# A change to a kernel

A Trainium2 kernel in Tile. Each change is traced through the code before it is run; then its result is given, and at the end why.

## The inputs

From the reference program:

~~~python
D_MODEL = 1024
BATCH = 1
SEQ = 512
DEPTH = 2
N_MIXERS = 4
HEAD_DIM = 64
N_HEADS_GROUP = D_MODEL // (N_MIXERS * HEAD_DIM)
GROUP_WIDTH = N_HEADS_GROUP * HEAD_DIM
MIX_WIDTH = N_MIXERS * GROUP_WIDTH
Q_BLK = 128
GRID_W = 64
NA_ROWS = 8
NA_COLS = 16
DIFF_QK_DIM = HEAD_DIM // 2
DIL_PATTERNS = ((128, 1), (512, 4), (2048, 16))
MLA_Q_RANK = D_MODEL // 4
MLA_KV_RANK = D_MODEL // 8
MLA_NOPE = HEAD_DIM
MLA_ROPE = HEAD_DIM // 2
MLA_V = HEAD_DIM
ROPE_THETA = 10000.0
T5_BUCKETS = 32
T5_MAX_DIST = 1024
T5_HEADS = 2 * N_HEADS_GROUP
D_FF = ((8 * D_MODEL + 3 * 256 - 1) // (3 * 256)) * 256
IN_WIDTH = 9 * GROUP_WIDTH + MLA_Q_RANK + MLA_KV_RANK + MLA_ROPE
EPS = 1e-6
kernel_name = 'hybrid_parallel_heads_encoder'
_drawn_inputs = setup_inputs
def setup_inputs(seed: int = 0) -> dict:
    key = jax.random.key(seed)
    ks = jax.random.split(key, 17)
    H = N_HEADS_GROUP
    def nrm(k, shape, scale):
        return jax.random.normal(k, shape, jnp.float32) * scale
    return {
        'x': nrm(ks[0], (BATCH, SEQ, D_MODEL), 1.0),
        'attn_norm': 1.0 + nrm(ks[1], (DEPTH, D_MODEL), 0.05),
        'w_in': nrm(ks[2], (DEPTH, D_MODEL, IN_WIDTH), D_MODEL ** -0.5),
        'na_rpb': nrm(ks[3], (DEPTH, H, 2 * NA_ROWS - 1, 2 * NA_COLS - 1), 0.1),
        'diff_lambda': nrm(ks[4], (DEPTH, 4, DIFF_QK_DIM), 0.1),
        'diff_subln': 1.0 + nrm(ks[5], (DEPTH, HEAD_DIM), 0.05),
        'mla_q_norm': 1.0 + nrm(ks[6], (DEPTH, MLA_Q_RANK), 0.05),
        'w_uq': nrm(ks[7], (DEPTH, MLA_Q_RANK, H * (MLA_NOPE + MLA_ROPE)), MLA_Q_RANK ** -0.5),
        'mla_kv_norm': 1.0 + nrm(ks[8], (DEPTH, MLA_KV_RANK), 0.05),
        'w_ukv': nrm(ks[9], (DEPTH, MLA_KV_RANK, H * (MLA_NOPE + MLA_V)), MLA_KV_RANK ** -0.5),
        't5_table': nrm(ks[10], (T5_BUCKETS, T5_HEADS), 0.1),
        'w_o': nrm(ks[11], (DEPTH, MIX_WIDTH, D_MODEL), MIX_WIDTH ** -0.5),
        'ffn_norm': 1.0 + nrm(ks[12], (DEPTH, D_MODEL), 0.05),
        'w_gate': nrm(ks[13], (DEPTH, D_MODEL, D_FF), D_MODEL ** -0.5),
        'w_up': nrm(ks[14], (DEPTH, D_MODEL, D_FF), D_MODEL ** -0.5),
        'w_down': nrm(ks[15], (DEPTH, D_FF, D_MODEL), D_FF ** -0.5),
        'final_norm': 1.0 + nrm(ks[16], (D_MODEL,), 0.05),
    }
def setup_inputs(seed=0):
    import zlib
    import numpy as np
    out = dict(_drawn_inputs(seed))
    spreads = {}
    factors = {'na_rpb': 5.962, 'mla_q_norm': 8.0, 'mla_kv_norm': 8.0}
    for name, (base, spread) in spreads.items():
        noise = np.random.default_rng([zlib.crc32(name.encode()), seed]).standard_normal(out[name].shape)
        drawn = base * np.exp(spread * noise) if base else spread * noise
        out[name] = __import__('jax').numpy.asarray(drawn.astype(out[name].dtype))
    for name, factor in factors.items():
        out[name] = (out[name] * factor).astype(out[name].dtype)
    return out
~~~

## The kernel

This version passes the check below. Parts that the changes do not touch are left out, as marked.

~~~python
import math
from contextlib import ExitStack
import numpy as np
import concourse.bass as bass
import concourse.tile as tile
from concourse import mybir
from concourse.masks import make_identity
from concourse._compat import with_exitstack
F32 = mybir.dt.float32
F32R = mybir.dt.float32r
AF = mybir.ActivationFunctionType
ALU = mybir.AluOpType
AX = mybir.AxisListType
PSUM = bass.MemoryType.PSUM
P = 128
D = 1024
S = 512
NL = 2
KD = D // P
DFF = 2816
KF = DFF // P
EPS = 1e-6
BIG = 3.0e38
SLAB = 1024
SEL0, SEL1 = 576, 640
# ... lines 26 to 32 stand in the diff
N_IN = 21
@with_exitstack
def tile_encoder(ctx, tc, xT, gains, lamv, w_in, w_kr, w_uq, w_ukv, w_o0, w_o1, w_o2, w_gu, w_dn,
                 t5, na_in, na_ed, onehot, crow, rope, sel, na_mask, na_emask, out):
    nc = tc.nc
    pool = lambda name, **k: ctx.enter_context(tc.tile_pool(name=name, bufs=1, **k))
    cst = pool("cst")
    wts = pool("wts")
    ps = pool("ps", space=PSUM)
    drm = pool("drm", space=bass.MemoryType.DRAM)
    def acc_bank(nm):
        return ps.tile([P, 512], F32, tag="acc", name=nm, bufs=2)
    def stat_bank(nm):
        return ps.tile([P, 512], F32, tag="sm", name=nm, bufs=1)
    def wide(nm, dt=F32):
        return cst.tile([P, 2, S], dt, tag="h", name=nm, bufs=12)
    def res_tiles(nm):
        made = {}
        def at(k):
# ... lines 52 to 54 left out
        return at
    x = res_tiles("in")
    for k in range(KD):
        nc.sync.dma_start(x(k), xT[:, k, :])
    gn = cst.tile([P, G_N], F32, name="gn")
    nc.sync.dma_start(gn, gains)
# ... lines 61 to 70 left out
    def slab(src, n, lo_eng, nm):
        raw = wts.tile([P, SLAB], F32, tag="raw", name=f"raw_{nm}", bufs=3)
        nc.sync.dma_start(raw[:, :n], src)
        hi = wts.tile([P, SLAB], F32R, tag="whi", name=f"whi_{nm}", bufs=2)
        lo = wts.tile([P, SLAB], F32R, tag="wlo", name=f"wlo_{nm}", bufs=2)
        nc.scalar.copy(hi[:, :n], raw[:, :n])
        step = 512 if lo_eng is nc.gpsimd else SLAB
        for c in range(0, n, step):
            c = slice(c, min(n, c + step))
            lo_eng.tensor_tensor(lo[:, c], raw[:, c], hi[:, c].bitcast(F32), op=ALU.subtract)
        return hi, lo
    def split(hi, lo, src, hi_eng=None):
        nc.scalar.copy(hi, src)
        nc.vector.tensor_tensor(lo, src, hi.bitcast(F32), op=ALU.subtract)
    def dense_steps(pt, w, xs, wcol, first=True, last=True):
        whi, wlo = w
        nk = len(xs)
        for k in range(nk):
            nc.tensor.matmul(pt, whi[:, k, wcol], xs[k][:, 0, :], start=first and k == 0, stop=False)
            yield 1.0
            nc.tensor.matmul(pt, whi[:, k, wcol], xs[k][:, 1, :], start=False, stop=False)
            yield 1.0
        for k in range(nk):
            nc.tensor.matmul(pt, wlo[:, k, wcol], xs[k][:, 0, :], start=False, stop=last and k == nk - 1)
            yield 1.0
    def dense(*a, **k):
        for _ in dense_steps(*a, **k):
            pass
    def norm_inputs(x, gcol, nm):
        hs = []
        acc = cst.tile([P, S], F32, tag="ssq", name=f"ssq_{nm}", bufs=1)
        for k in range(KD):
# ... lines 103 to 107 left out
            hs.append(h)
        for k in range(KD):
# ... lines 110 to 112 left out
                sq = cst.tile([P, S], F32, tag="sq", name=f"sq_{nm}{k}", bufs=2)
                nc.scalar.activation(sq, x(k), AF.Square)
                nc.gpsimd.tensor_tensor(acc, acc, sq, op=ALU.add)
        return hs, acc
    def rms_column(sums, n, nm):
        pt = stat_bank(f"ms_{nm}")
        for c in range(4):
            for i, t in enumerate(sums):
                nc.tensor.matmul(pt[:, c : c + 1], t[:, c * P : (c + 1) * P], ones[:, :1],
                                 start=i == 0, stop=i == len(sums) - 1)
        col = cst.tile([P, 4], F32, tag="col", name=f"col_{nm}", bufs=4)
        nc.vector.tensor_scalar(col, pt[:, :4], 1.0 / n, EPS, op0=ALU.mult, op1=ALU.add)
        r = cst.tile([P, 4], F32, tag="rcol", name=f"rcol_{nm}", bufs=4)
        nc.gpsimd.tensor_tensor(r, col, mhalf[:, :4], op=ALU.pow)
        return r
    def rms_rows(r, nm):
        dg = cst.tile([P, 4, P], F32, tag="ssq", name=f"dg_{nm}", bufs=1)
# ... lines 130 to 136 left out
    def inv_rms(sums, n, nm):
        r = rms_column(sums, n, nm)
        return r, rms_rows(r, nm)
    hs, ssq = norm_inputs(x, G_ATT, "a0")
    selr = []
    for i, n in enumerate((SEL0, SEL1)):
        t = wts.tile([P, SLAB], F32, tag="raw", name=f"raw_sel{i}", bufs=3)
# ... lines 144 to 146 left out
        selr.append(d)
# ... lines 148 to 157 left out
    nc.sync.dma_start(tab, t5)
    oh = wts.tile([32, SLAB], F32, tag="raw", name="oh", bufs=3)
    nc.sync.dma_start(oh, onehot)
    cr = wts.tile([8, SLAB], F32, tag="raw", name="cr", bufs=3)
    nc.sync.dma_start(cr, crow)
    xd = drm.tile([P, KD, S], F32, name="xd")
    tb = drm.tile([8, SLAB], F32, name="tb")
    def distance_table():
        for i in range(2):
            pt = stat_bank(f"t5_{i}")
            c = slice(i * 512, (i + 1) * 512)
            nc.tensor.matmul(pt[:8], tab, oh[:, c], start=True, stop=True)
            tbs = cst.tile([8, 512], F32, tag="sq", name=f"tbs{i}", bufs=2)
            nc.vector.scalar_tensor_tensor(tbs, pt[:8], -1.0, cr[:, c], op0=ALU.mult, op1=ALU.add)
            nc.sync.dma_start(tb[:, c], tbs)
    lv = wts.tile([P, NL, 4, 32], F32, tag="raw", name="lv", bufs=3)
    nc.sync.dma_start(lv, lamv.partition_broadcast(P))
    nlam = []
    for l in range(NL):
# ... lines 177 to 185 left out
        nc.vector.tensor_tensor(nl, le[:, 1:2], le[:, 0:1], op=ALU.subtract)
        nc.vector.tensor_scalar(nl, nl, -init, None, op0=ALU.add)
        nlam.append(nl)
    def attention(l, xsrc, x, hs, ssq, pl):
        k8 = lambda w, c: tuple(t.rearrange("p (k c) -> p k c", c=c) for t in w)
        ALL = slice(0, P)
        g = {}
        def st_tile(nm, dt=F32R):
# ... lines 194 to 202 stand in the diff
            t = tmp(nm)
            nc.vector.scalar_tensor_tensor(t, pt, sc, bc, op0=ALU.mult, op1=ALU.mult)
            return t
        def pair_q(qf, nm):
            q = st_tile(f"qs_{nm}")
            nc.scalar.copy(q[0:64, 0, :], qf[0:64])
            nc.scalar.copy(q[64:128, 1, :], qf[64:128])
            nc.vector.tensor_tensor(q[64:128, 0, :], qf[0:64], q[0:64, 0, :].bitcast(F32), op=ALU.subtract)
            nc.vector.tensor_tensor(q[0:64, 1, :], qf[64:128], q[64:128, 1, :].bitcast(F32), op=ALU.subtract)
            return q
        def pair_k(kf, nm):
            ks = []
            for h in range(2):
                k = st_tile(f"ks_{nm}{h}")
                a, b = slice(64 * h, 64 * h + 64), slice(64 - 64 * h, 128 - 64 * h)
                nc.scalar.copy(k[a, 0, :], kf[a])
                nc.scalar.copy(k[b, 0, :], kf[a])
                nc.vector.tensor_tensor(k[a, 1, :], kf[a], k[a, 0, :].bitcast(F32), op=ALU.subtract)
                nc.gpsimd.tensor_tensor(k[b, 1, :], kf[a], k[a, 0, :].bitcast(F32), op=ALU.subtract)
                ks.append(k)
            return ks
        def v_tile(nm):
            return pl.tile([P, 4, 4, 2, 64], F32R, tag="v", name=f"v_{nm}{l}", bufs=2)
        def v_split(v, c, src, scale):
            sv = src.rearrange("p (h d) -> p h d", h=4)
            for a in range(2):
                h = slice(a, 4, 2)
# ... lines 230 to 232 left out
        def v_tokens(lhs, rhs, nk, col, nm):
            v = g[f"v{nm}"] = v_tile(nm)
            pts = [acc_bank(f"v_{nm}{l}{i}") for i in range(2)]
            for k0 in range(0, nk, 4):
                for c in range(4):
                    o = pts[c // 2][:, (c % 2) * 256 : (c % 2) * 256 + 256]
                    t = slice(c * P, (c + 1) * P)
                    for k in range(k0, min(nk, k0 + 4)):
                        whi, wlo = rhs(k)
                        for i, (a, b) in enumerate(((0, whi), (0, wlo), (1, whi))):
                            nc.tensor.matmul(o, lhs[k][:, a, t], b, start=c % 2 == 0 and k == 0 and i == 0,
                                             stop=c % 2 == 1 and k == nk - 1 and i == 2, skip_group_check=True)
# ... lines 245 to 267 stand in the diff
        def p_latent(i, nm):
            pt = yield from in_tile(IN_D + i, nm)
            f = g[nm] = tmp(nm)
            nc.vector.tensor_tensor(f, pt, g["rb"], op=ALU.mult)
            sq = g["sq", nm] = cst.tile([P, S], F32, tag="sq", name=f"sq{nm}_{l}", bufs=2)
            nc.scalar.activation(sq, f, AF.Square)
        def normed(s, g0, nm):
            t = wide(f"cn_{nm}_{l}", F32R)
# ... lines 276 to 280 left out
        def p_qnorm():
            g["fqc"] = rms_column([g["sq", "cq0"], g["sq", "cq1"]], 256, f"q{l}")
            g["cn"] = [normed(g[f"cq{i}"], G_MQ + 2 * l + i, f"q{i}") for i in range(2)]
            yield 1.0
        def p_qnorm_rows():
            g["fq"] = rms_rows(g["fqc"], f"q{l}")
            yield 4.0
        def p_knorm():
            g["fkc"] = rms_column([g["sq", "ckv"]], 128, f"kv{l}")
            g["kn"] = [normed(g["ckv"], G_MKV + l, "k")]
            yield 0.5
        def p_knorm_rows():
            g["fk"] = rms_rows(g["fkc"], f"kv{l}")
            yield 4.0
        def rope_tile(nm):
            t = wts.tile([P, 2, S], F32, tag="raw", name=f"rope{nm}_{l}", bufs=3)
            nc.sync.dma_start(t, rope)
            return t
        def p_rope_key():
            rt = rope_tile("k")
            w = k8(slab(w_kr[l], 512, nc.gpsimd, f"kr{l}"), 64)
            pt = acc_bank(f"kr{l}")
            yield from dense_steps(pt[:64], w, hs, slice(0, 64))
            ka, kb = tmp("kra"), tmp("krb")
            nc.vector.tensor_tensor(ka[:32], pt[0:32], rt[0:32, 0, :], op=ALU.mult)
            nc.vector.tensor_tensor(kb[:32], pt[32:64], rt[32:64, 1, :], op=ALU.mult)
            nc.vector.tensor_tensor(ka[:32], ka[:32], kb[:32], op=ALU.add)
            nc.vector.tensor_tensor(ka[:32], ka[:32], g["rb"][:32], op=ALU.mult)
            kr = g["kr"] = pl.tile([P, S], F32R, tag="kr", name=f"krs_{l}", bufs=1)
            nc.scalar.copy(kr[0:32], ka[0:32])
            nc.scalar.copy(kr[64:96], ka[0:32])
            nc.vector.tensor_tensor(kr[32:64], ka[0:32], kr[0:32].bitcast(F32), op=ALU.subtract)
            nc.vector.tensor_tensor(kr[96:128], ka[0:32], kr[0:32].bitcast(F32), op=ALU.subtract)
        DSC = -(96.0 ** -0.5)
        def p_rope_query():
            g["wq"] = k8(slab(w_uq[l], SLAB, nc.gpsimd, f"uq{l}"), 512)
            g["wk"] = k8(slab(w_ukv[l], 512, nc.gpsimd, f"ukv{l}"), 512)
            rt = rope_tile("q")
            ra, rb = tmp("ra"), tmp("rb")
            for i, t in enumerate((ra, rb)):
                pt = acc_bank(f"ur{i}{l}")
                yield from dense_steps(pt, g["wq"], g["cn"], slice((2 + i) * P, (3 + i) * P))
                nc.vector.scalar_tensor_tensor(t, pt, DSC, rt[:, i, :], op0=ALU.mult, op1=ALU.mult)
            nc.vector.tensor_tensor(ra, ra, rb, op=ALU.add)
# ... lines 325 to 337 stand in the diff
            if hh == 0:
                g["qr", p] = st_tile(f"qr{p}")
            pt = stat_bank(f"qr{p}{hh}{l}")
            spread(pt, 2 * p + hh, 0, g["rn"])
            nc.scalar.copy(g["qr", p][:, hh, :], pt)
            yield 2.0
        def p_c(p, j):
            nm = f"{'qk'[j]}c{p}"
            pt = yield from in_tile(IN_C + 2 + 2 * p + j, nm)
            f = scaled(pt, (-0.125, 1.0)[j], g["rb"], nm)
            g["qk"[j] + "c", p] = (pair_q, pair_k)[j](f, f"c{p}")
        def p_aq(p):
            pt = yield from in_tile(IN_A + 2 + 2 * p, f"qa{p}")
            f = tmp(f"qa{p}")
            nc.vector.tensor_tensor(q3(f), blk3(pt), blk3(g["rb"]), op=ALU.mult)
            nc.vector.tensor_tensor(qe(f), edge(pt), edge(g["rb"]), op=ALU.mult)
            g["qa", p] = pair_q(f, f"a{p}")
        def p_ak(p):
            pt = yield from in_tile(IN_A + 3 + 2 * p, f"ka{p}")
            g["ka", p] = pair_k(scaled(pt, -0.125, g["rb"], f"ka{p}"), f"a{p}")
        def p_av(p):
            if p == 0:
                g["va"] = v_tile("a")
            pt = yield from in_tile(IN_A + p, f"va{p}")
            f = g["vf", p] = tmp(f"va{p}")
            cols = lambda t: t.rearrange("p (r j i) -> p j r i", r=8, j=4)
            nc.vector.tensor_tensor(f.rearrange("p (j r i) -> p j r i", j=4, r=8), cols(pt), cols(g["rb"]),
                                    op=ALU.mult)
        def p_avt(p):
# ... lines 367 to 370 left out
            for a in range(2):
                h = 2 * p + a
                split(g["va"][:, :, h, a, :], g["va"][:, :, h, 1 - a, :], tv[:, :, a, :])
            yield 2.0
        def p_abias():
            raw = wts.tile([P, 4, 144], F32, tag="raw", name=f"nar_{l}", bufs=3)
            a = na_in[l]
# ... lines 378 to 380 left out
            bi = st_tile("nabi", F32).rearrange("p a (b c) -> p (a b) c", b=2).rearrange("p h (s c) -> p h s c", s=2)
# ... lines 382 to 384 left out
            rw = wts.tile([P, 4, 8, 24], F32, tag="raw", name=f"naw_{l}", bufs=3)
            a = na_ed[l]
# ... lines 387 to 390 left out
            be = st_tile("nabe", F32).rearrange("p a (b c) -> p (a b) c", b=2).rearrange("p h (s c) -> p h s c", s=2)
# ... lines 392 to 395 left out
            yield 0.0
        def p_out(part, ms, kts, first):
            kts = [mix[k] for k in kts]
            nk = len(kts)
            w = slab((w_o0, w_o1, w_o2)[part][l][:, ms[0] * nk * P : (ms[-1] + 1) * nk * P], SLAB, nc.gpsimd,
                     f"wo{part}{ms[0]}{l}")
            w = tuple(t.rearrange("p (m k c) -> p m k c", m=len(ms), k=nk) for t in w)
            for i, m in enumerate(ms):
                pt = acc_bank(f"wo{part}{m}{l}")
                yield from dense_steps(pt, (w[0][:, i], w[1][:, i]), kts, ALL)
                if first:
                    xi = cst.tile([P, S], F32, tag="sq", name=f"xi{m}_{l}", bufs=2)
                    nc.sync.dma_start(xi, xsrc[:, m, :])
                    nc.vector.tensor_tensor(x(m), xi, pt, op=ALU.add)
                else:
                    nc.vector.tensor_tensor(x(m), x(m), pt, op=ALU.add)
        mix = {}
        def mix_tile(m, p):
            if (m, p) not in mix:
                mix[m, p] = pl.tile([P, 2, S], F32R, tag="mix", name=f"mix{m}{p}_{l}", bufs=4)
            return mix[m, p]
        def small(tag, nm):
            return pl.tile([P, 1], F32, tag=tag, name=f"{tag}_{nm}", bufs=8)
        def soft(e, sc, bias, nm):
            mx, den, rd = small("mx", nm), small("den", nm), small("rd", nm)
            src = sc
            if bias is None:
                nc.vector.tensor_reduce(mx, sc, axis=AX.X, op=ALU.min)
            else:
                src = e
                nc.vector.tensor_tensor_reduce(out=e, in0=sc, in1=bias, scale=1.0, scalar=BIG,
# ... lines 427 to 432 left out
        def score_bank(nm):
            return ps.tile([P, 512], F32, tag="sc", name=f"sc_{nm}", bufs=2)
        def t5_tile(h):
            if ("t5", h) not in g:
                t = g["t5", h] = pl.tile([P, 896], F32, tag="aux", name=f"t5_{h}_{l}", bufs=2)
                a = tb[h : h + 1, :]
                nc.sync.dma_start(t, bass.AP(tensor=a.tensor, offset=a.offset, ap=[[1, P], [1, 896]]))
            return g["t5", h]
        def t5_bias(h, qb):
            return t5_tile(h)[:, 511 + P * qb : P * qb - 1 if qb else None : -1]
        def s_d(p, hh, qb, nm):
            q, k, qr, kr = g["dq", p], g["dk", p][hh], g["qr", p], g["kr"]
            sc, t = score_bank(nm), slice(qb * P, (qb + 1) * P)
            nc.tensor.matmul(sc, q[:, hh, t], k[:, 0, :], start=True, stop=False)
            nc.tensor.matmul(sc, q[:, hh, t], k[:, 1, :], start=False, stop=False)
            nc.tensor.matmul(sc, qr[:, hh, t], kr, start=False, stop=True)
            e = e_tile(nm)
            rd = soft(e, sc, None, nm)
            nc.vector.tensor_scalar(e, e, rd, None, op0=ALU.mult)
            return e
        def s_c(p, hh, qb, nm):
            q, k = g["qc", p], g["kc", p][hh]
            sc, t = score_bank(nm), slice(qb * P, (qb + 1) * P)
            nc.tensor.matmul(sc, q[:, hh, t], k[:, 0, :], start=True, stop=False)
            nc.tensor.matmul(sc, q[:, hh, t], k[:, 1, :], start=False, stop=True)
            e = e_tile(nm)
            rd = soft(e, sc, t5_bias(4 + 2 * p + hh, qb), nm)
            nc.vector.tensor_scalar(e, e, rd, None, op0=ALU.mult)
            return e
        def b_stack(p, hh, k):
            c, j = divmod(k, 2)
            if j == 0:
                g["sb", p, hh, c] = st_tile(f"sb{p}{hh}{c}")
            t = g["sb", p, hh, c]
            pt = stat_bank(f"sb{p}{hh}{c}{j}{l}")
            spread(pt, 2 * hh + c, j, g["qk"[j] + "b", p])
# ... lines 469 to 472 left out
        def p_stack(p, hh, k):
            b_stack(p, hh, k)
            yield 2.0
        def s_b(p, hh, qb, nm):
            t = slice(qb * P, (qb + 1) * P)
            es, rs = [], []
            for c in range(2):
                s = g["sb", p, hh, c]
                sc = score_bank(f"{nm}{c}")
                nc.tensor.matmul(sc, s[:, 0, t], s[:, 1, :], start=True, stop=True)
                es.append(e_tile(f"{nm}{c}"))
                rs.append(soft(es[c], sc, t5_bias(2 * p + hh, qb), f"{nm}{c}"))
# ... lines 485 to 488 left out
        def fold(m, p, hh, pv):
# ... lines 490 to 492 left out
            r, o = slice(64 * hh, 64 * hh + 64), slice(64 - 64 * hh, 128 - 64 * hh)
# ... lines 494 to 496 left out
        def plain_fin(m):
            def fin(p, hh, pv):
                of = fold(m, p, hh, pv)
                if hh:
                    mt = mix_tile(m, p)
                    split(mt[:, 0, :], mt[:, 1, :], of)
                    ready.add((m, p))
            return fin
        def b_fin(p, hh, pv):
# ... lines 506 to 508 left out
            sq = pl.tile([P, S], F32, tag="ob", name=f"obs{p}_{l}", bufs=1)
            nc.scalar.activation(sq, of, AF.Square)
            def sums():
# ... lines 512 to 514 left out
                col = pl.tile([P, 8], F32, tag="bcol", name=f"obc{p}_{l}", bufs=2)
                nc.vector.tensor_scalar(col, pt[:, :8], 1.0 / 64, EPS, op0=ALU.mult, op1=ALU.add)
                rc = pl.tile([P, 8], F32, tag="bcol", name=f"obr{p}_{l}", bufs=2)
                nc.gpsimd.tensor_tensor(rc, col, mhalf, op=ALU.pow)
                g["obw", p] = pl.tile([P, 8, 64], F32, tag="ob", name=f"obw{p}_{l}", bufs=1)
                nc.vector.tensor_copy(g["obw", p], rc.unsqueeze(2).to_broadcast([P, 8, 64]))
            def rows():
# ... lines 522 to 528 left out
                split(mt[:, 0, :], mt[:, 1, :], of)
# ... lines 530 to 532 left out
        def full_unit(m, p, hh, qb, score, fin, v, need, rate):
            nm = f"{m}{p}{hh}{qb}{l}"
            qp, qq = divmod(qb, 2)
            u = {"need": need, "rate": rate}
            def S_():
                u["e"] = score(p, hh, qb, nm)
            def T_():
                if qq == 0:
                    g["pt", m] = [pl.tile([P, 4, 256], F32R, tag="PT", name=f"t{a}_{nm}", bufs=2) for a in "hl"]
                th, tl = g["pt", m]
                tp = ps.tile([P, 512], F32, tag="tp", name=f"tp_{nm}", bufs=2)
                for j in range(4):
                    nc.tensor.transpose(tp[:, j * P : (j + 1) * P], u["e"][:, j * P : (j + 1) * P], ident)
                tv = tp.rearrange("p (j q) -> p j q", j=4)
                c = slice(qq * P, (qq + 1) * P)
                split(th[:, :, c], tl[:, :, c], tv)
            def V_():
                th, tl = g["pt", m]
                if qp == 0:
                    g["pv"] = ps.tile([P, 512], F32, tag="pv", name=f"pv_{nm}", bufs=1)
                o = g["pv"][:, qp * 256 : (qp + 1) * 256]
                for j in range(4):
                    vj = g[v][:, j, 2 * p + hh].rearrange("p a d -> p (a d)")
                    nc.tensor.matmul(o, vj, th[:, j, :], start=j == 0, stop=False)
                    nc.tensor.matmul(o, vj, tl[:, j, :], start=False, stop=j == 3)
                if qp == 1:
                    fin(p, hh, g["pv"])
                    if hh:
                        ready.add(("pv", m, p))
            u.update(S=S_, T=T_, V=V_ if qq else None)
            return u
# ... lines 564 to 572 left out
        def grid_unit(p, hh, b2, need, rate):
            nm = f"0{p}{hh}{b2}{l}"
            u = {"need": need, "rate": rate}
            def S_():
                kk = g["ka", p][hh].rearrange("p t (r j i) -> p t j r i", r=8, j=4)
                sc = score_bank(nm)
                e = g["ae", p, hh, b2] = e_tile(nm)
                for bb in range(2):
                    b = 2 * b2 + bb
                    c = slice(bb * 256, (bb + 1) * 256)
                    jj = slice(b, b + 2) if b < 3 else slice(0, 4, 3)
                    lhs = g["qa", p][:, hh, b * P : (b + 1) * P]
                    nc.tensor.matmul(sc[:, c], lhs, kk[:, 0, jj], start=True, stop=False)
                    nc.tensor.matmul(sc[:, c], lhs, kk[:, 1, jj], start=False, stop=True)
                    bt = g["ab"][0 if b < 3 else 1][:, 2 * p + hh].rearrange("p s k -> p (s k)")
                    rd = soft(e[:, c], sc[:, c], bt, f"{nm}{bb}")
                    nc.vector.tensor_scalar(e[:, c], e[:, c], rd, None, op0=ALU.mult)
            def T_():
                if b2 == 0:
                    return
                ee = g["ae", p, hh, 0], g["ae", p, hh, 1]
                th, tl = g["pt", 0] = [pl.tile([P, 8, P], F32R, tag="PT", name=f"t{a}_{nm}", bufs=2) for a in "hl"]
                for h in range(2):
# ... lines 596 to 600 left out
                    hs_ = slice(4 * h, 4 * h + 4)
                    split(th[:, hs_, :].rearrange("p a b -> p (a b)"), tl[:, hs_, :].rearrange("p a b -> p (a b)"), tp)
            def V_():
# ... lines 604 to 606 left out
                outs = {0: slice(0, 4, 3), 1: slice(0, 2), 2: slice(1, 3), 3: slice(2, 4)}
                for n, j in enumerate((0, 2, 1, 3)):
                    o = pvb[:, outs[j], :]
                    vj = g["va"][:, j, 2 * p + hh].rearrange("p a d -> p (a d)")
                    for i, pp in enumerate((th, tl)):
                        nc.tensor.matmul(o, vj, pp[:, 2 * j : 2 * j + 2, :], start=n == 0 and i == 0,
                                         stop=n == 3 and i == 1, skip_group_check=True)
                of = fold(0, p, hh, pv)
                if hh:
                    mt = mix_tile(0, p)
                    for f, q in ((blk3, q3), (edge, qe)):
                        split(f(mt[:, 0, :]), f(mt[:, 1, :]), q(of))
# ... lines 619 to 624 stand in the diff
            for fn, a, key, gate in pieces:
                while any(k not in ready for k in gate):
# ... lines 627 to 674 stand in the diff
        piece(p_c, 1, 1)
        piece(p_av, 0, gate=[("pv", 3, 1)])
        piece(p_av, 1)
        piece(p_avt, 0)
        piece(p_aq, 0)
        piece(p_avt, 1)
        piece(p_ak, 0)
# ... lines 682 to 689 stand in the diff
            debt[0] += n
            while debt[0] > 0:
                c = next(fill_steps, None)
                if c is None:
                    debt[0] = 0.0
                    return
                debt[0] -= c
        def until(need):
            while any(d not in done for d in need):
                if next(fill_steps, None) is None:
                    assert all(d in done for d in need), need
                debt[0] = 0.0
        units = []
        RB, RD, RC, RA = RATES
# ... lines 704 to 715 stand in the diff
                    units.append(full_unit(2, p, hh, qb, s_c, plain_fin(2), "vc",
                                           [("in_values", IN_C, "c"), ("p_c", p, 1), ("out", 0, 1)], RC))
# ... lines 718 to 724 stand in the diff
            later.append((now[0] + n, fn))
        heads = [(0, 1), (1, 0), (1, 1)]
# ... lines 727 to 733 stand in the diff
            j = i + LEAD
            if j < len(units):
# ... lines 736 to 744 stand in the diff
            pend.clear()
            for d, fn in [x_ for x_ in later if x_[0] <= i]:
                fn()
            later[:] = [x_ for x_ in later if x_[0] > i]
            fill(rate / 3)
            if 0 <= i < len(units):
                units[i]["T"]()
                if units[i]["V"]:
                    pend.append(units[i]["V"])
            fill(rate / 3)
        pend = []
        with tc.manual_schedule(engines={mybir.EngineType.PE}):
            until([("p_stack", 0, 0, 3)])
# ... lines 758 to 765 stand in the diff
        act = []
        for m in range(KF):
            pts = []
            for j in range(2):
                w = slab(w_gu[l, m, j], SLAB, nc.vector, f"gu{m}{j}{l}")
                w = tuple(t.rearrange("p (k c) -> p k c", c=P) for t in w)
                pt = acc_bank(f"gu{m}{j}{l}")
                dense(pt, w, hs, slice(0, P))
                pts.append(pt)
            t = lambda n: pl.tile([P, S], F32, tag=n, name=f"{n}{m}_{l}", bufs=2)
            g, u, th = t("g"), t("u"), t("th")
            nc.vector.tensor_tensor(g, pts[0], r_bc, op=ALU.mult)
            nc.scalar.activation(th, g, AF.Tanh, scale=0.5)
            nc.vector.scalar_tensor_tensor(u, pts[1], 0.5, r_bc, op0=ALU.mult, op1=ALU.mult)
            nc.vector.scalar_tensor_tensor(th, th, 1.0, g, op0=ALU.add, op1=ALU.mult)
            nc.gpsimd.tensor_tensor(u, u, th, op=ALU.mult)
            a = pl.tile([P, 2, S], F32R, tag="act", name=f"act{m}_{l}", bufs=KF)
            split(a[:, 0, :], a[:, 1, :], u)
            act.append(a)
        for m in range(KD):
            pt = acc_bank(f"dn{m}{l}")
            for i, k0 in enumerate(range(0, KF, 8)):
                n = min(8, KF - k0)
                w = slab(w_dn[l, m][:, k0 * P : (k0 + n) * P], n * P, nc.vector, f"dn{m}{i}{l}")
                w = tuple(t.rearrange("p (k c) -> p k c", c=P) for t in w)
                dense(pt, w, act[k0 : k0 + n], slice(0, P), first=k0 == 0, last=k0 + n == KF)
# ... lines 792 to 798 left out
    for l in range(NL):
        if l:
            hs, ssq = norm_inputs(x, G_ATT + KD * l, f"a{l}")
        x = res_tiles(l)
        with tc.tile_pool(name=f"att{l}", bufs=1) as pl:
            attention(l, xd if l else xT, x, hs, ssq, pl)
        hs, ssq = norm_inputs(x, G_FFN + KD * l, f"f{l}")
        with tc.tile_pool(name=f"ffn{l}", bufs=1) as pl:
            ffn(l, x, hs, ssq, pl)
    acc = cst.tile([P, S], F32, tag="ssq", name="ssq_fin", bufs=1)
    for k in range(KD):
# ... lines 810 to 812 left out
            sq = cst.tile([P, S], F32, tag="sq", name=f"sq_fin{k}", bufs=2)
            nc.scalar.activation(sq, x(k), AF.Square)
            nc.vector.tensor_tensor(acc, acc, sq, op=ALU.add)
    _, bc = inv_rms([acc], D, "fin")
    for k in range(KD):
# ... lines 818 to 823 left out
def _tiles(w, c):
    k, m = w.shape
    return w.reshape(k // P, P, m // c, c).transpose(2, 1, 0, 3).reshape(m // c, P, (k // P) * c)
def _layout(i):
# ... lines 828 to 830 left out
    o["xT"] = a["x"][0].T.reshape(KD, P, S).transpose(1, 0, 2)
    cols = lambda v: v.reshape(-1, P).T
    o["gains"] = np.concatenate(
        [cols(a["attn_norm"]), cols(a["ffn_norm"]), cols(a["final_norm"]), cols(a["mla_q_norm"]),
         cols(a["mla_kv_norm"]), np.concatenate([a["diff_subln"].T] * 2, 0)], 1)
    o["lamv"] = a["diff_lambda"].reshape(NL, 4, 32)
    wi, kr = [], []
    half = np.concatenate([np.arange(16, 32), np.arange(16)])
    for l in range(NL):
        w = a["w_in"][l]
        g = lambda j, n=256: w[:, 256 * j : 256 * j + n]
        sl = [_tiles(g(9), P), _tiles(w[:, 2560:2688], P)]
        for q, k, v in ((6, 7, 8), (3, 4, 5)):
            vv = g(v)
            sl.append(np.stack([_tiles(vv[s : s + 512], 256)[0] for s in (0, 512)]))
            tq, tk = _tiles(g(q), P), _tiles(g(k), P)
            sl.append(np.stack([tq[0], tk[0], tq[1], tk[1]]))
        sl.append(_tiles(g(2), P))
        tq, tk = _tiles(g(0), P), _tiles(g(1), P)
        sl.append(np.stack([tq[0], tk[0], tq[1], tk[1]]))
        wi.append(np.concatenate(sl, 0))
        r = w[:, 2688:2720]
        kr.append(_tiles(np.concatenate([r, r[:, half]], 1), 64)[0])
    o["w_in"] = np.stack(wi)
    o["w_kr"] = np.stack(kr)
    uq, ukv, wo, gu, dn = [], [], [], [], []
    for l in range(NL):
        w = a["w_uq"][l].reshape(256, 4, 96)
        w = np.concatenate([w[:, :, :64].reshape(256, 256), w[:, :, 64:].reshape(256, 128),
                            w[:, :, 64:][:, :, half].reshape(256, 128)], 1)
        uq.append(_tiles(w, 512)[0])
# ... lines 862 to 868 stand in the diff
    for j in range(3):
        o[f"w_o{j}"] = np.stack([w[j] for w in wo])
    o["w_gu"], o["w_dn"] = np.stack(gu), np.stack(dn)
    o["t5"] = a["t5_table"]
    rp = a["na_rpb"]
    o["na_in"] = np.concatenate([np.zeros((NL, 4, 16), f), rp[..., 7:23].reshape(NL, 4, 240),
                                 np.zeros((NL, 4, 16), f)], 2)[..., ::-1]
    z = np.zeros((NL, 4, 15, 1), f)
    sides = [np.concatenate([rp[..., 8:31], z], 3).reshape(NL, 4, 360),
             np.concatenate([rp[..., 0:23], z], 3).reshape(NL, 4, 360)]
    ed = []
    for t in sides:
        for c in range(8):
            n = 7 - c
            ed.append(np.concatenate([t[..., n:], np.zeros((NL, 4, n + 8), f)], 2))
    o["na_ed"] = np.stack(ed, 1)
    d = 511 - np.arange(SLAB)
    oh = np.zeros((32, SLAB), f)
    oh[_bucket(d), np.arange(SLAB)] = 1.0
# ... lines 888 to 891 left out
    o["crow"] = np.concatenate([np.zeros((4, SLAB), f), np.tile(row, (4, 1))], 0)
# ... lines 893 to 895 left out
    o["rope"] = np.stack([np.tile(np.concatenate([cos, cos], 0), (4, 1)),
                          np.tile(np.concatenate([-sin, sin], 0), (4, 1))], 1)
# ... lines 898 to 900 left out
        for c in (128 * q + 64, 128 * q + 96, SEL0 + 160 * q + 32, SEL0 + 160 * q + 96):
            s[32 * q + m, c + m] = 1.0
    o["sel"] = s
    i1 = np.arange(P) % 16
    mk = np.zeros((P, 2, P), f)
    mk[:, 0] = np.where(i1[None, :] >= i1[:, None], 0, BIG)
    mk[:, 1] = np.where(i1[None, :] < i1[:, None], 0, BIG)
    o["na_mask"] = mk
    side = (np.arange(P) // 8) % 2
    o["na_emask"] = np.stack([np.where(side == 0, 0, BIG), np.where(side == 1, 0, BIG)], 1).astype(f)
    return {n: np.ascontiguousarray(v) for n, v in o.items()}
_INS = ["xT", "gains", "lamv", "w_in", "w_kr", "w_uq", "w_ukv", "w_o0", "w_o1", "w_o2", "w_gu", "w_dn", "t5", "na_in", "na_ed",
        "onehot", "crow", "rope", "sel", "na_mask", "na_emask"]
def kernel(**inputs):
    import concourse.bacc as _bacc
    from concourse.bass_utils import run_bass_kernel_spmd as _run
    nc = _bacc.Bacc("TRN2", target_bir_lowering=False, num_devices=1)
    data = _layout(inputs)
    arrays, args = {}, []
    for name in _INS:
        a = data[name]
        arrays[f"in_{name}_dram"] = a
        args.append(nc.dram_tensor(f"in_{name}_dram", a.shape, mybir.dt.from_np(a.dtype), kind="ExternalInput").ap())
    args.append(nc.dram_tensor("out_0_dram", (P, KD, S), F32, kind="ExternalOutput").ap())
    with tile.TileContext(nc, **TCKW) as tc:
        tile_encoder(tc, *args)
    r = _run(nc, [arrays], core_ids=[0])
    got = r.results[0]["out_0_dram"]
    return np.ascontiguousarray(got.transpose(1, 0, 2).reshape(D, S).T)[None]
~~~

## The check

Each version is built for the chip and then run in the instruction-level simulator with its race detector on. The run must end, and the outputs must be finite and agree with the reference within bounds. A version can fail by a data race, a semaphore race, a deadlock, NaN or inf, wrong values, a read of memory that it has not written, or a refusal by the build. The simulator fills memory that was never written with NaN and refuses most reads of bytes that still belong to an earlier tile. Tile gives a tile its slot at its first write; tiles of one tag take their slots in the order in which the code first writes them, while other ready work may be reordered; a deadlock over slots is found when the kernel is built. The race detector takes semaphore waits and drains, with what follows from them, as order. Queue order serves between TensorE's matmuls and transposes, except in the row-tile case below; on another engine it does not order a compute instruction's write after an earlier compute instruction's read, whatever the distance. It also counts as data races, when nothing orders them, two engines on one PSUM bank and 32-partition quadrant, reads included; two matmuls from different row tiles of one tiling mode into one bank and quadrant; and two Pool instructions in which different Q7 cores both read or both write the same 16 partitions, the cores being counted from each operand's start partition. A wait on an engine's compute instruction covers its earlier compute instructions. Most reads of SBUF or PSUM bytes last written under another tensor's name are refused, padding included.

## Change 1, to the kernel above

~~~diff
--- before.py
+++ after.py
@@ -26,7 +26,7 @@
 TCKW = dict(schedule_with_timeline_sim=True)
 LEAD = 2
 RATES = (12.0, 12.0, 9.0, 12.0)
-NST = 9
+NST = 11
 G_ATT, G_FFN, G_FIN, G_MQ, G_MKV, G_SUB = 0, 16, 32, 40, 44, 46
 G_N = 48
 IN_D, IN_C, IN_B, IN_A = 0, 3, 9, 15
@@ -194,9 +194,9 @@
             return pl.tile([P, 2, S], dt, tag="st", name=f"{nm}_{l}", bufs=NST)
         def tmp(nm):
             return pl.tile([P, S], F32, tag="qf", name=f"{nm}_{l}", bufs=4)
-        def in_tile(i, nm):
+        def in_tile(i, nm, bank=None):
             w = k8(slab(w_in[l, i], SLAB, nc.gpsimd, f"{nm}{l}"), P)
-            pt = acc_bank(f"ip_{nm}{l}")
+            pt = (bank or acc_bank)(f"ip_{nm}{l}")
             yield from dense_steps(pt, w, hs, ALL)
             return pt
         def scaled(pt, sc, bc, nm):
@@ -245,23 +245,25 @@
                             yield 0.5
                     if k0 + 4 >= nk:
                         v_split(v, c, o, col()[:, c : c + 1])
-        def in_values(i, nm, mid=None):
+        def in_values(i, nm):
             wa = k8(slab(w_in[l, i], SLAB, nc.gpsimd, f"v{nm}a{l}"), 256)
             wb = k8(slab(w_in[l, i + 1], SLAB, nc.gpsimd, f"v{nm}b{l}"), 256)
-            yield from v_tokens(hs, lambda k: tuple(t[:, k % 4, :] for t in (wa if k < 4 else wb)), KD,
-                                lambda: g["rc"], nm)
-        def p_norm():
-            g["rc"] = rms_column([ssq], D, f"at{l}")
-            yield 0.5
+            def col():
+                if "rc" not in g:
+                    g["rc"] = rms_column([ssq], D, f"at{l}")
+                return g["rc"]
+            yield from v_tokens(hs, lambda k: tuple(t[:, k % 4, :] for t in (wa if k < 4 else wb)), KD, col, nm)
         def p_norm_rows():
             g["rb"] = rms_rows(g["rc"], f"at{l}")
             yield 4.0
         def p_table():
             distance_table()
             yield 8.0
-        def p_b(p, j):
+        def p_b(p, j, bank=None):
             sc, nm = ((-(32.0 ** -0.5), "qb"), (1.0, "kb"))[j]
-            pt = yield from in_tile(IN_B + 2 + 2 * p + j, f"{nm}{p}")
+            pt = yield from in_tile(IN_B + 2 + 2 * p + j, f"{nm}{p}", bank)
+            if "rb" not in g:
+                yield from p_norm_rows()
             f = scaled(pt, sc, g["rb"], f"{nm}{p}")
             t = g[nm, p] = st_tile(f"{nm}n{p}")
             split(t[:, 0, :], t[:, 1, :], f)
@@ -325,13 +327,14 @@
             nc.vector.tensor_tensor(ra, ra, g["fq"], op=ALU.mult)
             rn = g["rn"] = st_tile("rn")
             split(rn[:, 0, :], rn[:, 1, :], ra)
-        def p_d(p):
-            pt = acc_bank(f"uq{p}{l}")
-            yield from dense_steps(pt, g["wq"], g["cn"], slice(p * P, (p + 1) * P))
-            g["dq", p] = pair_q(scaled(pt, DSC, g["fq"], f"qn{p}"), f"d{p}")
-            pt = acc_bank(f"uk{p}{l}")
-            yield from dense_steps(pt, g["wk"], g["kn"], slice(p * P, (p + 1) * P))
-            g["dk", p] = pair_k(scaled(pt, 1.0, g["fk"], f"kn{p}"), f"d{p}")
+        def p_d(p, j):
+            pt = acc_bank(f"u{'qk'[j]}{p}{l}")
+            if j == 0:
+                yield from dense_steps(pt, g["wq"], g["cn"], slice(p * P, (p + 1) * P))
+                g["dq", p] = pair_q(scaled(pt, DSC, g["fq"], f"qn{p}"), f"d{p}")
+            else:
+                yield from dense_steps(pt, g["wk"], g["kn"], slice(p * P, (p + 1) * P))
+                g["dk", p] = pair_k(scaled(pt, 1.0, g["fk"], f"kn{p}"), f"d{p}")
         def p_dv():
             yield from v_tokens(g["kn"], lambda k: tuple(t[:, 0, 256:512] for t in g["wk"]), 1, lambda: g["fkc"], "d")
         def p_qr(p, hh):
@@ -619,6 +622,7 @@
             u.update(S=S_, T=T_, V=V_ if b2 else None)
             return u
         pieces, done, ready = [], set(), set()
+        B_, C_, D_, A_ = [(1, 0), (1, 1)], [(2, 0), (2, 1)], [(3, 0), (3, 1)], [(0, 0), (0, 1)]
         def piece(fn, *a, key=None, gate=()):
             pieces.append((fn, a, key or (fn.__name__,) + a, gate))
         def chain():
@@ -627,48 +631,36 @@
                     yield None
                 yield from fn(*a)
                 done.add(key)
-        def head_piece():
-            pts = []
-            for j in range(2):
-                nm = ("qb0", "kb0")[j]
-                pt = yield from in_tile(IN_B + 2 + j, nm)
-                pts.append(pt)
-                if j == 0:
-                    yield from p_norm()
-            yield from p_norm_rows()
-            for j in range(2):
-                sc, nm = ((-(32.0 ** -0.5), "qb"), (1.0, "kb"))[j]
-                f = scaled(pts[j], sc, g["rb"], f"{nm}0")
-                t = g[nm, 0] = st_tile(f"{nm}n0")
-                split(t[:, 0, :], t[:, 1, :], f)
-        piece(head_piece, key=("p_b", 0, 1))
+        piece(in_values, IN_B, "b")
+        piece(p_b, 0, 0, score_bank)
+        piece(p_b, 0, 1, score_bank)
         if l == 0:
             piece(p_table)
-        piece(in_values, IN_B, "b")
+        piece(p_latent, 0, "cq0")
         for k in range(4):
             piece(p_stack, 0, 0, k)
+        piece(p_latent, 1, "cq1")
         piece(p_b, 1, 0)
+        piece(p_qnorm)
         piece(p_b, 1, 1)
-        piece(p_latent, 0, "cq0")
-        piece(p_latent, 1, "cq1")
-        piece(p_qnorm)
+        piece(p_qnorm_rows)
         piece(p_latent, 2, "ckv")
         piece(p_rope_key)
-        piece(p_qnorm_rows)
         piece(p_knorm)
         piece(p_rope_query)
+        piece(p_d, 0, 0)
         piece(p_knorm_rows)
-        piece(p_d, 0)
         piece(p_qr, 0, 0)
+        piece(p_d, 0, 1)
         piece(p_dv)
         piece(p_qr, 0, 1)
-        piece(p_d, 1)
-        piece(p_qr, 1, 0)
-        piece(p_qr, 1, 1)
         piece(p_c, 0, 0)
         piece(p_c, 0, 1)
         piece(in_values, IN_C, "c", gate=[("pv", 1, 1)])
-        B_, C_, D_, A_ = [(1, 0), (1, 1)], [(2, 0), (2, 1)], [(3, 0), (3, 1)], [(0, 0), (0, 1)]
+        piece(p_d, 1, 0)
+        piece(p_qr, 1, 0)
+        piece(p_d, 1, 1)
+        piece(p_qr, 1, 1)
         for i, ms in enumerate((range(0, 4), range(4, 8))):
             piece(p_out, 0, ms, B_, True, key=("out", 0, i), gate=B_)
         piece(p_c, 1, 0)
@@ -682,8 +674,8 @@
         piece(p_abias)
         piece(p_aq, 1)
         piece(p_ak, 1)
-        for i, ms in enumerate((range(0, 4), range(4, 8))):
-            piece(p_out, 1, ms, D_, False, key=("out", 1, i), gate=D_)
+        for i in range(4):
+            piece(p_out, 1, range(2 * i, 2 * i + 2), D_ + C_, False, key=("out", 1, i), gate=D_ + C_)
         fill_steps = chain()
         debt = [0.0]
         def fill(n):
@@ -704,12 +696,12 @@
         for p in range(2):
             for hh in range(2):
                 for qb in range(4):
-                    units.append(full_unit(1, p, hh, qb, s_b, b_fin, "vb", [("p_stack", 0, 0, 3), ("p_b", p, 1)], RB))
+                    units.append(full_unit(1, p, hh, qb, s_b, b_fin, "vb", [("p_stack", 0, 0, 3)], RB))
         for p in range(2):
             for hh in range(2):
                 for qb in range(4):
                     units.append(full_unit(3, p, hh, qb, s_d, plain_fin(3), "vd",
-                                           [("p_d", p), ("p_dv",), ("p_qr", p, hh)], RD))
+                                           [("p_d", p, 1), ("p_dv",), ("p_qr", p, hh)], RD))
         for p in range(2):
             for hh in range(2):
                 for qb in range(4):
@@ -718,7 +710,7 @@
         for p in range(2):
             for hh in range(2):
                 for b2 in range(2):
-                    units.append(grid_unit(p, hh, b2, [("p_avt", 1), ("p_ak", p), ("p_abias",)] + [("out", 1, 1)] * (hh * p), RA))
+                    units.append(grid_unit(p, hh, b2, [("p_avt", 1), ("p_ak", p), ("p_abias",)] + [("out", 1, 3)] * (hh * p), RA))
         later = []
         now = [0]
         def after(n, fn):
@@ -727,7 +719,7 @@
         stack_at = {}
         for h, (p, hh) in enumerate(heads):
             for k in range(4):
-                stack_at[4 * (h + 1) - LEAD - 4 + k] = (p, hh, k)
+                stack_at.setdefault(4 * (h + 1) - LEAD - 3 + k // 2, []).append((p, hh, k))
         def step(i):
             now[0] = i
             rate = units[min(max(i, 0), len(units) - 1)]["rate"]
@@ -736,9 +728,9 @@
                 until(units[j]["need"])
                 units[j]["S"]()
             fill(rate / 3)
-            if i in stack_at:
-                p, hh, k = stack_at[i]
-                until([("p_b", p, 1)] if p else [])
+            for p, hh, k in stack_at.get(i, ()):
+                if p:
+                    until([("p_b", 1, 1)])
                 b_stack(p, hh, k)
             for v in pend:
                 v()
@@ -758,8 +750,8 @@
             for i in range(-LEAD, len(units) + 1):
                 step(i)
             fill(1e9)
-            for m in range(0, 8, 2):
-                for _ in p_out(2, range(m, m + 2), C_ + A_, False):
+            for m in range(0, 8, 4):
+                for _ in p_out(2, range(m, m + 4), A_, False):
                     pass
     def ffn(l, x, hs, ssq, pl):
         _, r_bc = inv_rms([ssq], D, f"ff{l}")
@@ -862,7 +854,7 @@
         w = a["w_ukv"][l].reshape(128, 4, 128)
         ukv.append(np.concatenate([w[:, :, :64].reshape(128, 256), w[:, :, 64:].reshape(128, 256)], 1))
         w = a["w_o"][l].reshape(8, P, 8, P)
-        wo.append([w[k].transpose(1, 2, 0, 3).reshape(P, -1) for k in ([2, 3], [6, 7], [4, 5, 0, 1])])
+        wo.append([w[k].transpose(1, 2, 0, 3).reshape(P, -1) for k in ([2, 3], [6, 7, 4, 5], [0, 1])])
         gu.append(np.stack([_tiles(a["w_gate"][l], P), _tiles(a["w_up"][l], P)], 1))
         dn.append(_tiles(a["w_down"][l], P))
     o["w_uq"], o["w_ukv"] = np.stack(uq), np.stack(ukv)
~~~

### Trace

1. Hunks in order.
 - `NST` 9 → 11: tag "st", [P,2,S] at 4 KiB a partition, two more slots.
 - `in_tile` takes `bank`, so `p_b(0, j)` accumulates in tag "sc" (2 PSUM slots) in place of "acc" (2).
 - `in_values` drops `mid`; `p_norm` goes, and `col()` makes `g["rc"]` lazily.
 - `p_b` runs `p_norm_rows` if "rb" is missing.
 - `p_d` splits into `j` = 0 (wq, cn, fq) and 1 (wk, kn, fk).
 - `B_, C_, D_, A_` move up; `head_piece` goes; the piece list is reordered.
 - `p_out` part 1 now covers D_+C_ in four pieces of two `m`; part 2 covers A_ in two of four.
 - Units' needs, `stack_at` and the `w_o` packing follow.

2. Names and keys. `score_bank` is defined before `piece(p_b, 0, 0, score_bank)` runs. That piece's key becomes `("p_b", 0, 0, score_bank)`. Does anything still wait for `("p_b", 0, 1)`? The B units' need is now only `("p_stack", 0, 0, 3)`, and the stack code calls `until([("p_b", 1, 1)])` only for `p` nonzero; that key is made by `piece(p_b, 1, 1)`. D units ask for `("p_d", p, 1)`, which `piece(p_d, p, 1)` provides for each `p`. The grid units ask for `("out", 1, 3)`, which `range(4)` provides. Closed: no need is left without a producer.

3. Who writes `g["rc"]` and `g["rb"]` before they are read? `in_values(IN_B, "b")` runs first. In its last k0 group it calls `col()` at c = 0, which runs `rms_column([ssq], ...)` and stores "rc". Then `p_b(0, 0, score_bank)` finishes its dense and meets `if "rb" not in g: yield from p_norm_rows()`, reading that "rc". `dg` shares tag "ssq" (one slot) with ssq, whose last reads, the four ones-matmuls, precede it. The three uses of `acc`, `sm` and `sc` here hold 2, 1 and 2 banks. `p_b(0,0)`'s bank waits for `scaled`, which needs rb only. Closed by the order of those two pieces.

4. Output packing. Part 1 has two `m`, nk = 4: 2·4·128 = 1024 columns, exactly SLAB. Part 2 has four `m`, nk = 2: 1024 again. `[6, 7, 4, 5]` matches D_ then C_ if mixer 3 sits at w_o rows 6, 7, as `[6, 7]` for D_ had it; `[0, 1]` matches A_. Closed.

5. Gates by unit index. B units are 0–15, D 16–31, C 32–47, A 48–55. `in_values(IN_C, "c")` is gated on `("pv", 1, 1)`, added by unit 15's V at step 16. The `p_d(1, ·)` pieces now stand behind that gate; the first unit needing them is 24, asked at step 22. The first D unit, 16, is asked at step 14 and needs only pieces before the gate. `D_ + C_` becomes ready at step 48 (V of unit 47), and `("out", 1, 3)` is first asked for unit 54 at step 52. No assert in `until` fires from these printed lines.

6. `stack_at`: for h = 0 the keys are -1, -1, 0, 0 and unit 4's S runs at step 2; for h = 1 they are 3, 3, 4, 4 and unit 8's S runs at step 6. The stacks precede their scores. Closed.

7. Weight slots. `p_rope_query` does `g["wq"] = k8(slab(w_uq[l], ...))` and `g["wk"] = k8(slab(w_ukv[l], ...))`. Each `slab` writes one "whi" tile and one "wlo" tile, both tags with `bufs=2`. So these two slabs fill all of "whi" and all of "wlo". `k8` is only a rearranged view and copies nothing. The slots go free after the last reader: `p_d(1, 0)` for wq, `p_d(1, 1)` for wk.
 Which pieces stand between `p_rope_query` and those readers, and does one of them call `slab`? `p_d(0, 0)`, `p_knorm_rows`, `p_qr(0, 0)`, `p_d(0, 1)`, `p_dv` and `p_qr(0, 1)` call none in their printed lines; they read wq or wk, or use banks. Then comes `piece(p_c, 0, 0)`: `in_tile(IN_C + 2, ...)` opens with `slab(w_in[l, i], ...)`. After it come `p_c(0, 1)` with one slab and `in_values(IN_C, "c")` with two, and only then `p_d(1, 0)` and `p_d(1, 1)`.
 In the old list `p_d(0)` and `p_d(1)` both came before `p_c(0, 0)`, so wq and wk were dead by then.

8. Does the wait close into a cycle? `p_c(0, 0)`: `nc.scalar.copy(hi[:, :n], raw[:, :n])` is the first write of a third "whi" tile while wq and wk are live. It must wait for release of wq or wk. Release of wq needs the matmuls of `p_d(1, 0)`, traced later. `p_c(0, 0)`'s `dense_steps` matmuls read that "whi" tile, so they wait for the copy.
 Could PE run `p_d(1, 0)` first? The whole run sits under `tc.manual_schedule(engines={mybir.EngineType.PE})`, whose plain sense is that PE keeps the written order. Even with PE reordering allowed, `p_c(0, 0)` takes an `acc_bank` and `p_d(1, 0)` takes a later `acc_bank`; tiles of one tag are first written in the code's order, so `p_d`'s bank cannot be first written before `p_c`'s bank. Both routes give the cycle: p_c copy → release of wq → p_d(1, 0) matmul → p_c matmul → p_c copy.
 Release of wk gives the same cycle through `p_d(1, 1)`. `bufs` for "whi" and "wlo" is untouched by the diff, and nothing else releases either tile.

9. Could a gate or `until` change the order? `chain()` runs pieces strictly in list order, and `p_c(0, 0)` has no gate, so its instructions always come before those of `p_d(1, 0)`. The rate of filling only moves units' instructions between them. The p_out slabs come later still. The cycle is therefore met on every schedule, in layer 0.

10. Remaining places. Space: two "st" slots add 8 KiB; the pools' total cannot be formed, because the lines for `e_tile` and the row broadcasts are left out. A refusal for space stays possible but unsupported. "mix" has four slots, held by D_ and C_ until `out 1`; A's first mix write comes at step 52 after `until` has emitted `("out", 1, 3)`, so that one closes. "h" needs cn and kn dead before the new x tiles are all written, and `p_d(1, ·)` still precedes `p_out` part 0.

11. Weighing. The data order and keys of the new list hold, as do the weights' packing and the gates. The certain fault is the pair of weight slots held by wq and wk across `p_c(0, 0)`, `p_c(0, 1)` and `in_values` "c", because `p_d(1, 0)` and `p_d(1, 1)` were moved behind those three. The forecast is a deadlock over slots of "whi"/"wlo", found when the kernel is built; a refusal for SBUF space is a distant second.

Verdict before the run: it deadlocks (chance of passing: 4 in 100).

### Result

The version deadlocked.

~~~text
DeadlockException: Deadlock detected!
Tile whi_qc00_1271 (needed by I-1273, InstTensorCopy from kernel.py::76) is waiting for a slot of tag 'whi' of pool 'wts' (bufs=2); all of that tag's slots are held by whi_ukv0_1047, whi_uq0_1040.
Tile xi2_0_1927 (needed by I-1928, InstDMACopy from kernel.py::411) is waiting for a slot of tag 'sq' of pool 'cst' (bufs=2); all of that tag's slots are held by xi0_0_1876, xi1_0_1908.
Tile raw_vcb0_1553 (needed by I-1554, InstDMACopy from kernel.py::73) is waiting for a slot of tag 'raw' of pool 'wts' (bufs=3); all of that tag's slots are held by raw_kc00_1382, raw_qc00_1269, raw_vca0_1546.
Tile t5_5_0_2373 (needed by I-2374, InstDMACopy from kernel.py::442) is waiting for a slot of tag 'aux' of pool 'att0' (bufs=2); all of that tag's slots are held by t5_3_0_1235, t5_4_0_2249.
If the tiles on a line above must be live at the same time, raise bufs= for their tag or give some of them another tag.
  line 917, in kernel: with tile.TileContext(nc, **TCKW) as tc:
~~~

## Trying a fix

Steps 7 to 9 of the trace found this fault. The message's first line, bufs=2, shows whi_qc00_1271 waiting at I-1273 behind whi_ukv0_1047 and whi_uq0_1040, the tiles named there. The xi2, raw_vcb0 and t5_5 lines are likely work held up behind it.

~~~diff
--- before.py
+++ after.py
@@ -655,10 +655,10 @@
         piece(p_dv)
         piece(p_qr, 0, 1)
+        piece(p_d, 1, 0)
+        piece(p_d, 1, 1)
         piece(p_c, 0, 0)
         piece(p_c, 0, 1)
         piece(in_values, IN_C, "c", gate=[("pv", 1, 1)])
-        piece(p_d, 1, 0)
         piece(p_qr, 1, 0)
-        piece(p_d, 1, 1)
         piece(p_qr, 1, 1)
         for i, ms in enumerate((range(0, 4), range(4, 8))):
~~~

Both weight pairs now have their last readers before the next slab, so p_c's copies can take the slots. Of the "st" tiles the two p_qr pieces read only rn, and they stay deferred. The risk is tag "st": around p_c(0, 1) rn, qc0, two kc0 and seven D tiles, qr0 included, make exactly 11, provided the last B stack has been read. SBUF space also stays unproved, so passing is likely rather than certain. Chance of passing: 72 in 100.

The patched version passed the check.

The pass confirms that putting both `p_d(1, ·)` pieces before `p_c(0, 0)` cures the fault, in the check only, as nothing ran on a chip. It gives up deferring those two; their split and the later `p_qr(1, ·)` stay. The forecast's "read only rn" rests on the left-out body of `spread`. The run shows that "st" and SBUF space suffice, not that the count of 11 is exact.

## Why change 1 failed

Tile releases a tile only after all the instructions that access it, so a slot stays held until the last reader. A new tile of a full tag therefore cannot get a slot if every holder's last reader stands behind it in the fixed order. That a tile keeps its slot so long is Tile's rule; the message shows only who holds the slots. Before change 1, `p_d(0)`, `p_dv` and `p_d(1)` all preceded `piece(p_c, 0, 0)`.

On a chip. The build stops while the instructions are being ordered, so no program exists and nothing reaches a chip.

The trace in hindsight. The forecast was right. Step 7 decided it, by finding `p_c(0, 0)` between the two slabs and their last readers, and step 8 closed the cycle.

Step 5's "No assert in `until` fires" is borne out: the exception comes from `with tile.TileContext(nc, **TCKW) as tc:`, where scheduling is done on exit, so the kernel's code had run through without an assert.

Step 10 left the space total open because lines are left out. The patched version keeps `NST = 11` and passed, so the two added "st" slots fit. Step 8's manual-schedule reading was backed by the "acc" tag order.

To carry over. When pieces of a fixed order are moved, list each tile held across pieces, and check that no piece now standing before its last reader needs a new slot of the same tag when all `bufs` are held by tiles whose last access also comes later in that order.
